# A change to a kernel

A Trainium2 kernel in raw Bass. Each change is traced through the code before it is run; then its result is given, and at the end why.

## The inputs

From the reference program:

~~~python
D_MODEL = 1024
BATCH = 1
SEQ = 1024
DEPTH = 1
DEC_BATCH = 8
DEC_SEQ = 4
PAST_LEN = 8192
PAGE_SIZE = 128
HGRN_KD = 128
HGRN_HEADS = D_MODEL // HGRN_KD
HGRN_VD = D_MODEL // HGRN_HEADS
HGRN_K = HGRN_HEADS * HGRN_KD
HGRN_V = HGRN_HEADS * HGRN_VD
CHUNK = 16
CONV_DIM = D_MODEL
CONV_WIDTH = 31
D_FF = -(-8 * D_MODEL // (3 * 256)) * 256
EPS = 1e-6
IN_SIZES = (HGRN_K, HGRN_K, HGRN_V, HGRN_V, CONV_DIM, CONV_DIM, D_MODEL, D_MODEL)
IN_COLS = sum(IN_SIZES)
IN_SPLITS = tuple(int(s) for s in np.cumsum(IN_SIZES)[:-1])
kernel_name = "hgrn2_conformer_gated_hybrid_step"
_drawn_inputs = setup_inputs
def setup_inputs(seed: int = 0) -> dict:
    key = jax.random.key(seed)
    ks = jax.random.split(key, 24)
    f32 = jnp.float32
    nrm = lambda k, shape, s: jax.random.normal(k, shape, f32) * s
    d = D_MODEL
    return {
        "x_prompt": nrm(ks[0], (BATCH, SEQ, d), 1.0),
        "x_sample": nrm(ks[1], (DEC_BATCH, DEC_SEQ, d), 1.0),
        "state_hgrn": nrm(ks[2], (DEPTH, DEC_BATCH, HGRN_HEADS, HGRN_KD, HGRN_VD), 0.5),
        "state_conv": nrm(ks[3], (DEPTH, DEC_BATCH, CONV_WIDTH - 1, CONV_DIM), 0.5),
        "c_prompt": nrm(ks[4], (BATCH, d), 1.0),
        "c_sample": nrm(ks[5], (DEC_BATCH, d), 1.0),
        "w_ada": nrm(ks[6], (DEPTH, d, 6 * d), 0.5 * d ** -0.5),
        "b_ada": nrm(ks[7], (DEPTH, 6 * d), 0.02),
        "norm_mix_w": 1.0 + nrm(ks[8], (DEPTH, d), 0.02),
        "w_in": nrm(ks[9], (DEPTH, d, IN_COLS), d ** -0.5),
        "b_in": nrm(ks[10], (DEPTH, IN_COLS), 0.02),
        "lb_logits": nrm(ks[11], (DEPTH + 1, HGRN_K), 1.0),
        "hgrn_norm_w": 1.0 + nrm(ks[12], (DEPTH, HGRN_V), 0.02),
        "conv_dw_w": nrm(ks[13], (DEPTH, CONV_WIDTH, CONV_DIM), CONV_WIDTH ** -0.5),
        "conv_dw_b": nrm(ks[14], (DEPTH, CONV_DIM), 0.02),
        "conv_ln_w": 1.0 + nrm(ks[15], (DEPTH, CONV_DIM), 0.02),
        "conv_ln_b": nrm(ks[16], (DEPTH, CONV_DIM), 0.02),
        "w_out": nrm(ks[17], (DEPTH, HGRN_V + CONV_DIM, d), (HGRN_V + CONV_DIM) ** -0.5),
        "norm_ffn_w": 1.0 + nrm(ks[18], (DEPTH, d), 0.02),
        "w_ffn_in": nrm(ks[19], (DEPTH, d, 2 * D_FF), d ** -0.5),
        "w_ffn_out": nrm(ks[20], (DEPTH, D_FF, d), D_FF ** -0.5),
        "norm_final_w": 1.0 + nrm(ks[21], (d,), 0.02),
    }
def setup_inputs(seed=0):
    import zlib
    import numpy as np
    out = dict(_drawn_inputs(seed))
    spreads = {}
    factors = {'norm_mix_w': 2.902,
     'hgrn_norm_w': 8.0,
     'conv_dw_b': 8.0,
     'conv_ln_w': 8.0,
     'conv_ln_b': 8.0,
     'norm_ffn_w': 8.0,
     'norm_final_w': 2.747}
    for name, (base, spread) in spreads.items():
        noise = np.random.default_rng([zlib.crc32(name.encode()), seed]).standard_normal(out[name].shape)
        drawn = base * np.exp(spread * noise) if base else spread * noise
        out[name] = __import__('jax').numpy.asarray(drawn.astype(out[name].dtype))
    for name, factor in factors.items():
        out[name] = (out[name] * factor).astype(out[name].dtype)
    return out
~~~

## The kernel

This version passes the check below. Parts that the changes do not touch are left out, as marked.

~~~python
import itertools
from contextlib import ExitStack
import concourse.bass as bass
from concourse import mybir
F32, F32R, I32 = mybir.dt.float32, mybir.dt.float32r, mybir.dt.int32
ACT = mybir.ActivationFunctionType
ALU = mybir.AluOpType
ds = bass.ds
P = 128
D = 1024
NJ = D // P
TP = 1024
NS, LS = 8, 4
TS = NS * LS
T = TP + TS
G, GW = 3, T // 3
NC = TP // P
LV = 7
HB = P // 2
TAPS = 31
HIST = TAPS - 1
UT = HIST + T
US = HIST + LS
FF = 2816
NF = FF // P
NSEQ = 1 + NS
EPS = 1e-6
SQ, SF, SV, SOG, SA, SB, SGA, SGB = range(8)
ORDER = (SB, SA, SV, SQ, SF, SOG, SGA)
NT = len(ORDER)
SH1, SC1, G1, SH2, SC2, G2 = range(6)
NADA = 4
V_BIN, V_MIX, V_HN, V_DWB, V_LNW, V_LNB, V_FFN, V_FIN = 0, 64, 72, 80, 88, 96, 104, 112
NVA = 120
V_ADA, V_LB0, V_LB1 = NVA, NVA + 48, NVA + 56
NVB = 64
V_DW = NVA + NVB
NDW = TAPS * NJ
NVEC = V_DW + NDW
N_VT0, N_VT1, N_MISC, N_DG, N_LV = range(5)
(N_SATT, N_KT0, N_KT1, N_KTS, N_KV0, N_KV1, N_O0, N_O1, N_OS, N_KVS0, N_KVS1, N_OT0, N_OT1, N_OT2) = range(11, 25)
NFILL = 25
BAND, LVB = 32, 5
SLOTS = 4
N_ADA1 = N_LV + 4
ADA_AT = {N_MISC: 0, N_SATT: 1}
ADA_BACK = {N_ADA1: 0, N_KTS: 1}
ACT_FILLS = (N_VT0, N_VT1, N_KT0, N_KT1, N_O0, N_O1, N_OS)
ADA_COL, BACK_COL = 384, 368
NREADY = LV + 2
R_START, R_LEVEL, R_VBLK = 1, 2, LV + 2
SAMPLE_SLOT, SAMPLE_SLOT0 = 10, 17
TAP_SLOT, TAP_SLOT0 = 11, 9
# ... lines 54 to 60 stand in the diff
LAST_AT = {step: n for n, step in enumerate(LAST)}
LAST_AFTER = (1, 3, 5, 7, 7)
LOW_AT = tuple(range(0, 30, 5)) + (30,)
R_X2 = REC7 + len(LAST)
R_Y = R_X2 + 2 * G
R_Y_GRP = 1 + 1 + 2 * 3
ZT = NT * NJ
Z_OUT = ZT + NJ
B_FFN = Z_OUT + 2 * G * NJ
T_FFN = Z_OUT + G * NJ
OUT_K = (8, 8, NF - 16)
B_OUT = tuple(B_FFN + 2 * NF + 3 * NJ * g for g in range(G))
T_OUT = tuple(T_FFN + NF + NJ * g for g in range(G))
X2_AT = {1: 0, 5: 1}
X2_BESIDE = {1: {0: 0, 1: 1}, 2: {1: 0, 4: 1}}
PEELED0 = 6
KH = NJ // 2
PRODUCTS = 7
P_A11, P_S2, P_S1, P_S3, P_A12, P_S4, P_A22 = range(PRODUCTS)
C_S2, C_S3, C_T1, C_G2, C_U1 = range(1, 6)
C_READS = 5
BANK_OF = (0, 1, 3, 2, 0, 3, 2)
FIRST_IN_BANK = (P_A11, P_S2, P_S1, P_S3)
TAIL0_AT = {1: 0, 3: 1, 7: 2, 8: 3, 9: 4, 10: 5, 11: 6, 12: 7}
STORE0_AT = {9: 0, 11: 1, 13: 2}
SCALE0_AT = {3: (0, 1), 4: (2, 3), 5: (4, 5), 6: (6, 7)}
TAIL1_AT = {(0, 1): 0, (1, 2): 1, (2, 2): 2, (3, 0): 3, (3, 2): 4, (4, 0): 5, (4, 2): 6, (5, 0): 7}
COPY1_AT = {(2, 1): 2, (2, 2): 3, (3, 1): 4, (3, 2): 5, (4, 1): 6, (4, 2): 7}
SCALE1_AT = {(1, 1): range(0, NJ // 2), (2, 0): range(NJ // 2, NJ)}
TURN_AT = {(5, 2): 0, (6, 0): 1, (6, 1): 2, (6, 2): 3, (7, 0): 4, (7, 1): 5, (7, 2): 6}
BACK_AT = tuple(range(f, min(f + 3, NF)) for f in range(0, NF, 3))
T_HI_AT = {(1, 0): 0, (2, 0): 1, (3, 0): 2, (4, 0): 3}
T_LOW_AT = {(2, 0): 0, (3, 0): 1, (4, 0): 2, (5, 0): 3}
BACK_SLOT = {(2, 0): 0, (3, 0): 1, (4, 0): 2, (4, 1): 3, (5, 1): 4, (6, 0): 5, (7, 0): 6, (7, 1): 7}
SUM_AT = {(4, 1): (0, 1), (5, 1): (2, 3)}
FIRST_AT = {(1, 2): "a21", (2, 1): "a22", (2, 2): "a11", (3, 1): "a12"}
CHUNKS = tuple((c * P, min(P, GW - c * P)) for c in range((GW + P - 1) // P))
N_TURNS = 2 * (NC + 1)
WADA = 4
FIRST_STEPS = tuple((kt, b) for kt in range(NJ - 2) for b in range(2)) + tuple(
    (kt, b) for b in range(2) for kt in range(NJ - 2, NJ))
HALF_PROMPT = (slice(0, TP // 2), slice(TP // 2, TP))
HIST_SLOT = 2 * SLOTS
FOLD_COL = 2 * P
M2 = 2 * NJ
MBUF = 7
M_FIRST = (6, 7, 12, 13, 4, 5, 14, 15, 10, 11, 8, 9, 0, 1, 2, 3)
M_AT = {1: range(16, 19), 2: range(19, 22), 3: range(22, 25), 4: range(25, 28), 5: range(28, 30), 6: range(30, 32),
        **{n: range(2 * n + 16, 2 * n + 18) for n in range(8, 16)}}
LN_EARLY = 12
LN_AT = {0: range(12, 16), 5: range(16, 18), 6: range(18, 20), 7: range(20, 24)}
RESIDUAL_AT = {0: (1,), 4: (2,), 5: (3,), 10: (4,), 11: (5,)}
ROW_PARTS = ((0, 512), (512, 512), (1024, TS))
class Idx:
    def __init__(self, n, i=None, per=0):
        assert per % 2 == 0
        self.n, self.i, self.per = n, i, per
    def __add__(self, m):
        return Idx(self.n + m, self.i, self.per)
    @property
    def v(self):
        return self.n if self.i is None else self.i * self.per + self.n
    @property
    def half(self):
        return self.n // 2 if self.i is None else self.i * (self.per // 2) + self.n // 2
# ... lines 126 to 173 left out
def program(nc, x_prompt, x_sample, state_hgrn, state_conv, c_prompt, c_sample, w_ada, b_ada, norm_mix_w, w_in, b_in,
# ... lines 175 to 179 left out
    merged = nc.dram_tensor("merged_scratch", (2 * NJ, P, T), F32, kind="Internal").ap()
    xt_dram = nc.dram_tensor("xt_scratch", (NJ, P, T), F32, kind="Internal").ap()
    x2_dram = nc.dram_tensor("x2_scratch", (NJ, P, 2 * GW), F32, kind="Internal").ap()
    hidden_dram = nc.dram_tensor("hidden_scratch", (NF, P, GW), F32, kind="Internal").ap()
    hist_dram = nc.dram_tensor("hist_scratch", (NJ, P, NS * HIST), F32, kind="Internal").ap()
# ... lines 185 to 346 left out
    m_first, m_loaded = [sem(f"m_first{i}") for i in range(M2)], [sem(f"m_loaded{i}") for i in range(MBUF)]
# ... lines 348 to 413 left out
    def rec7(n):
        return Idx(REC7 + LAST_AT[("rec", n)])
    def group(g):
        return slice(g * GW, (g + 1) * GW)
    def merged_at(c):
        g, m = divmod(c, M2)
        raw = x2[:, M_FIRST[c] // 2, group(1 + M_FIRST[c] % 2)] if g == 0 else mbuf[(c - M2) % MBUF][:, :]
        return raw, m_hi[m // NJ][:, m % NJ, group(g)], m_lo[m // NJ][:, m % NJ, group(g)]
    def m_landed(c):
        return (m_first[c], 16) if c < M2 else (m_loaded[(c - M2) % MBUF], 16 * ((c - M2) // MBUF + 1))
# ... lines 424 to 449 left out
    with ctx:
        block = ctx.enter_context(nc.Block())
        @block.sync
        def _(sp):
            def load_block(b, src, n=8):
                wait_apart(sp, met, w_split, 0 if b.i is None and b.n < 2 else (b + (-1)).v)
# ... lines 456 to 532 left out
            def recurrence_io(j, hh, f, before, f_before):
                if before is not None:
# ... lines 535 to 537 left out
                if hh is not None:
# ... lines 539 to 545 left out
            def body(h, t0, f, rec):
                for j in range(NT):
                    first = h.i is None and h.n == 0
                    load_block(t0 + j, win_v[:, :, ds(h.v * P + ORDER[j] * D, P)]) if not (first and j < 4) else None
                    if j == (4 if first else 1):
                        if first:
# ... lines 552 to 557 left out
                        if not rec:
                            load_ada(h, 0)
                    early = h.i is None and h.n < 2
                    recurrence_io(j, h + (-1) if rec else None, f,
# ... lines 562 to 564 left out
            def load_m(c):
                g, m = divmod(c, M2)
# ... lines 567 to 623 left out
            ahead = iter(range(M2, G * M2))
            for c in range(3):
                load_m(next(ahead))
            for n in range(G * NJ):
# ... lines 628 to 631 left out
                for part in RESIDUAL_AT.get(n, ()):
                    sp.wait_ge(m_split, M2)
# ... lines 634 to 636 left out
                for _ in M_AT.get(n, ()):
                    c = next(ahead, None)
                    if c is not None:
# ... lines 640 to 642 left out
            def ffn_out_block(g, n, kk, i=None):
                at_j = n * P if i is None else (i * 2 + n) * P
                load_block(Idx(B_OUT[g] + 3 * n + kk, i, 0 if i is None else 6),
# ... lines 646 to 740 left out
        def _(pe):
# ... lines 742 to 829 left out
            def products(b, outs, n, hi, lo, first, last_block, at_slot=None, slots=(), before_row=None):
                whi, wlo = w_hi[b.par], w_lo[b.par]
                pe.wait_ge(w_split, b.v + 1)
                for kt in range(n):
                    if before_row is not None:
                        before_row(kt)
                    for m, (w, x) in enumerate(((whi, hi), (whi, lo), (wlo, hi))):
                        for g, out in enumerate(outs):
                            last = mm(out, w[:, kt, :], x(kt, g), start=first and kt == 0 and m == 0,
# ... lines 839 to 861 left out
            def small(fill):
                if fill.i is None and fill.n < 2:
# ... lines 864 to 883 left out
            def rec_fill(n, hh, fill, of):
# ... lines 885 to 909 left out
                elif N_LV <= n < N_LV + LV:
                    lv = n - N_LV
# ... lines 912 to 939 left out
                elif n in (N_KV0, N_KV1):
                    read(N_KT0 + n - N_KV0)
                    for c in range(4):
                        cc = c + 4 * (n - N_KV0)
                        last = mm(bank[:, c * P:(c + 1) * P], ktok[:, cc, :], vtok[:, cc, :], start=True, stop=True)
                elif n in (N_O0, N_O1):
                    read(N_KV0 + n - N_O0)
# ... lines 947 to 974 left out
                if n in ADA_AT:
                    last = ada(bank, hh, ADA_AT[n])
                last.then_inc(fill_done, 1)
            def token_sums(bank, row, n):
                for c in range(0, n, P):
                    m = min(P, n - c)
                    last = mm(bank[0:m, c // P:c // P + 1], row[:, c:c + m], ones[:, :], start=True, stop=True)
                return last
            def body(h, t0, f, rec):
                first = h.i is None and h.n == 0
                at = [HIST_SLOT if first else 0]
                def slot():
                    if first and at[0] < HIST_SLOT + 4:
                        hist_turn(at[0] - HIST_SLOT)
                    n = fill_in_slot(at[0])
                    if rec and n is not None:
                        rec_fill(n, h + (-1), f + n, lambda m: f + m)
                    at[0] += 1
                for j in range(2 if first else 0, NT):
                    z_tile(t0 + j, slot, (1, 3, 5, 7))
            heads(pe, body, lambda: None)
            at = [0]
            def last_slot():
                n = at[0] - (at[0] > LAST_PAUSE)
                at[0] += 1
                if n >= len(LAST) or at[0] - 1 == LAST_PAUSE:
                    return
                kind, m = LAST[n]
                fill = Idx(REC7 + n)
                if kind == "rec":
                    rec_fill(m, Idx(NJ - 1), fill, rec7)
                    return
                bank = small(fill)
                if kind == "mu":
                    if m == 0:
                        pe.wait_ge(ysum_ready, NJ)
                    t0, w = ROW_PARTS[m]
                    last = mm(bank[:, 0:w], ones[:, :].to_broadcast([P, P]), ysum[:, t0:t0 + w], start=True, stop=True)
                elif kind == "lnss":
                    pe.wait_ge(ln_added, NJ - 1)
                    last = token_sums(bank, ysum, T)
                else:
                    if m == 0:
                        pe.wait_ge(ln_recip, 1)
                    last = rows_of(bank, *ROW_PARTS[m], rs9)
                last.then_inc(fill_done, 1)
            for j in range(NJ):
                z_tile(Idx(ZT + j), last_slot, LAST_AFTER, j == NJ - 1)
            def x2_fill(g, n):
                bank = small(Idx(R_X2 + 2 * g + n))
                if n == 0:
                    pe.wait_ge(x2_summed, NJ * (g + 1))
                    last = token_sums(bank, ysum[:, group(g)], GW)
                else:
                    pe.wait_ge(x2_recip, g + 1)
                    last = rows_of(bank, 0, GW, rs9)
                last.then_inc(fill_done, 1)
            for n in range(G * NJ):
                g, j = divmod(n, NJ)
                pe.wait_ge(*zfree(Idx(Z_OUT + n - 2)))
                for kk in range(2):
# ... lines 1036 to 1042 stand in the diff
                bank = small(Idx(fill + n))
                if n == 0:
                    pe.wait_ge(x3_summed, NJ * (g + 1))
                    last = token_sums(bank, ysum, GW)
                elif n == 1:
                    pe.wait_ge(y_recip, g + 1)
                    last = rows_of(bank, 0, GW, rs9)
                else:
                    if n == 2:
                        pe.wait_ge(*evac(Idx(fill + 1)))
                    (c0, m), hf = CHUNKS[(n - 2) // 2], n % 2
                    for j in range(4):
                        last = tr(bank[0:m, j * P:(j + 1) * P], x2[:, 4 * hf + j, g * GW + c0:g * GW + c0 + m], P)
                last.then_inc(fill_done, 1)
            def in_tile(f, x2_beside=None):
                t = Idx(T_FFN + f.n, f.i, f.per)
                pe.wait_ge(*zfree(t + (-2)))
                for kk in range(2):
                    products(Idx(B_FFN + 2 * f.n + kk, f.i, 2 * f.per), [Z[t.par][:, kk, 0:GW]], NJ,
                             lambda kt, _: h2_hi[:, kt, group(0)], lambda kt, _: h2_lo[:, kt, group(0)], True, True)
                    if kk == 1 and x2_beside is not None:
                        x2_fill(G - 1, x2_beside)
            pe.wait_ge(h2_ready, NJ)
            for f in range(PEELED0):
                in_tile(Idx(f), X2_AT.get(f))
            with pe.Fori(PEELED0 // 2, NF // 2) as i:
                for n in range(2):
                    in_tile(Idx(n, i, 2))
            def ffn_out(g, n, i=None, beside=None):
                per = 0 if i is None else 2
                t = Idx(T_OUT[g] + n, i, per)
                a_hi, a_lo = (act_hi, act_lo) if g < G - 1 else (act2_hi, act2_lo)
                pe.wait_ge(*zfree(t + (-2)))
                if g == 1 and i is None and n < 2:
                    pe.wait_ge(*read(NF - 1, C_G2 if n else C_T1))
                for kk in range(3):
                    products(Idx(B_OUT[g] + 3 * n + kk, i, 3 * per), [Z[t.par][:, 0, 0:GW]],
                             OUT_K[kk], lambda kt, _: a_hi[:, 8 * kk + kt, :],
                             lambda kt, _: a_lo[:, 8 * kk + kt, :], kk == 0, kk == 2,
                             None if beside is None else (lambda: beside(kk)), () if beside is None else (4,),
                             before_row=(lambda kt: pe.wait_ge(a_ready, NF * g + 8 * kk + kt + 1)) if n == 0 else None)
            with pe.Fori(0, NJ // 2) as i:
                for n in range(2):
                    ffn_out(0, n, i)
            def operand(pos, kt):
                low_rows, high_rows = kt, KH + kt
                return {P_A11: (h2_hi[:, low_rows, group(1)], h2_lo[:, low_rows, group(1)]),
                        P_S2: (h2_hi[:, high_rows, group(0)], h2_lo[:, high_rows, group(0)]),
                        P_S1: (h2_hi[:, low_rows, group(0)], h2_lo[:, low_rows, group(0)]),
                        P_S3: (h2_hi[:, low_rows, group(2)], h2_lo[:, low_rows, group(2)]),
                        P_A12: (h2_hi[:, high_rows, group(1)], h2_lo[:, high_rows, group(1)]),
                        P_S4: (h2_hi[:, high_rows, group(2)], h2_lo[:, high_rows, group(2)]),
                        P_A22: (t4_hi[kt][:, :], t4_lo[kt][:, :])}[pos]
            def product(p, pos):
                out = pair_bank(p, pos)
                fresh = pos in FIRST_IN_BANK
                for kt in range(KH):
                    x_hi, x_lo = operand(pos, kt)
                    w_h, w_l = q_hi[pos][:, kt, :], q_lo[p % 2][pos][:, kt, :]
                    mm(out, w_h, x_hi, start=fresh and kt == 0, stop=False, skip_group_check=not fresh)
                    mm(out, w_h, x_lo, start=False, stop=False, skip_group_check=not fresh)
# ... lines 1104 to 1172 left out
        def _(dve):
# ... lines 1174 to 1282 left out
            def rec_evac(n, hh, fill):
# ... lines 1284 to 1302 left out
                elif n == N_MISC:
                    if not (hh.i is None and hh.n == 0):
# ... lines 1305 to 1313 left out
                elif N_LV <= n < N_LV + LVB:
                    lv = n - N_LV
# ... lines 1316 to 1323 left out
                elif N_LV <= n < N_LV + LV:
                    lv = n - N_LV
# ... lines 1326 to 1338 left out
                elif n in (N_KV0, N_KV1):
                    if n == N_KV1:
                        wait(dve, state_stored, hh.v * 16)
                    for c in range(4):
                        cc = c + 4 * (n - N_KV0)
# ... lines 1344 to 1394 left out
            def samples_terms(h):
                dve.wait_ge(hist_loaded, (h.v + 1) * 16)
                wait(dve, gate_ready, h.v)
                first = us[:, :, 0:LS]
                windows = bass.AP(tensor=first.tensor, offset=first.offset, ap=[*first.ap, [1, TAPS]])
# ... lines 1400 to 1415 left out
            def channel_sum(h):
                y = at_head(yb, h.v - 1)
                st.settle()
                if h.i is None and h.n == 1:
# ... lines 1420 to 1422 left out
            def tile_read(j, h, t0):
                t = t0 + j
                kind = ORDER[j]
                if kind == SA:
# ... lines 1427 to 1432 left out
                elif kind in (SQ, SOG):
                    dve.wait_ge(sig_ready, h.v * 2 + (1 if kind == SQ else 2))
                    out = q if kind == SQ else tb
                    st.tell(V.scalar_tensor_tensor(g3(out[:, :]), z3(t.par), column(V_BIN + kind * NJ, h.v),
                                                   g3(tb[:, :]), ALU.add, ALU.mult), *zfree(t))
                elif kind == SF:
# ... lines 1439 to 1442 left out
            def body(h, t0, fl, rec):
                taps = iter(range(TAPS))
                hh = h + (-1)
                first = h.i is None and h.n == 0
                samples_at, taps_at = (SAMPLE_SLOT0, TAP_SLOT0) if first else (SAMPLE_SLOT, TAP_SLOT)
                for j in range(NT):
                    if not (first and j == 0):
# ... lines 1450 to 1452 left out
                    for s in range(SLOTS):
                        slot = SLOTS * j + s
                        n = fill_in_slot(slot)
                        if n == 0 and rec and h.i is None:
                            dve.wait_ge(masks_ready, 1)
                        if rec and n is not None:
                            rec_evac(n, hh, fl + n)
                        if rec and slot == GATE_SLOT:
                            gate_product(h, t0)
                        if rec and slot == SUM_SLOT:
                            channel_sum(h)
                        if first and HIST_SLOT <= slot < HIST_SLOT + 4:
# ... lines 1465 to 1472 left out
                        if slot >= taps_at:
                            if h.i is None and slot == taps_at:
                                dve.wait_ge(xt_first if first else xt_stored, 16)
                            for tap in itertools.islice(taps, 1 if first and slot in SLOW_SLOTS else 2):
# ... lines 1477 to 1497 left out
                dve.wait_ge(ln_sig, n + 1)
                st.tell(V.scalar_tensor_tensor(y, y, vec[:, V_LNB + j:V_LNB + j + 1], ln_temp(n), ALU.add, ALU.mult),
                        ln_done, n + 1)
            def merged_low(c):
                raw, m_h, m_l = merged_at(c)
                dve.wait_ge(m_hi_ready, c + 1)
                st.tell(V.tensor_tensor(m_l, raw, m_h.bitcast(F32), ALU.subtract), m_split, c + 1)
            to_centre, to_add = iter(()), iter(())
            to_scale, to_silu = iter(range(G * NJ)), iter(range(G * NJ))
            after = {("rec", N_O0): (4, 0), ("rec", N_O1): (4, 0), ("rec", N_OS): (8, 0), ("lnr", 2): (0, 4),
                     ("rec", N_KVS0): (4, 0), ("rec", N_KVS1): (4, 0), ("rec", N_OT0): (0, 4), ("rec", N_OT1): (0, 4)}
            def gated_first(j):
                c = NJ + j
                if j < 6:
                    dve.wait_ge(*m_landed(c))
                    own = merged_at(c)[0]
                else:
                    dve.wait_ge(*zfree(Idx(ZT + j)))
                    own = tab[j % 2][:, 0:GW]
                st.tell(V.tensor_tensor(merged_at(c)[0], own, yb[:, j, group(0)], ALU.mult), m_prod, j + 1)
            for n, (kind, m) in enumerate(LAST):
                fill = Idx(REC7 + n)
                bank = R[fill.par]
                if n in LOW_AT:
                    low(Idx(ZT + 1 + LOW_AT.index(n)))
                if kind == "rec":
                    rec_evac(m, h7, fill)
                    if m == N_DG:
                        gate_product(Idx(NJ), Idx(ZT))
                    if m == N_MISC:
                        channel_sum(Idx(NJ))
                    for j in (next(to_centre, None),):
                        if j is not None:
                            centre(j)
                    if m >= N_LV:
                        for j in (next(to_add, None),):
                            if j is not None:
                                add_square(j - 1)
                else:
                    dve.wait_ge(fill_done, fill.n + 1)
                if kind == "mu":
                    t0, w = ROW_PARTS[m]
                    st.tell(V.tensor_scalar(murow[:, t0:t0 + w], bank[:, 0:w], 1.0 / D, None, ALU.mult),
                            *evac(fill))
                    if m == 2:
                        dve.wait_ge(ysum_ready, NJ)
                        to_centre, to_add = iter(range(NJ)), iter(range(NJ + 1))
                elif kind == "lnss":
                    st.do(V.tensor_scalar(ms9[:, 0:NC], bank[:, 0:NC], 1.0 / D, EPS, ALU.mult, ALU.add))
                    st.tell(V.tensor_scalar(ms9[0:TS, NC:NC + 1], bank[0:TS, NC:NC + 1], 1.0 / D, EPS, ALU.mult,
                                            ALU.add), *evac(fill))
                elif kind == "lnr":
                    t0, w = ROW_PARTS[m]
                    st.tell(V.tensor_copy(ysum[:, t0:t0 + w], bank[:, 0:w]), *evac(fill))
                scales_now, silus_now = after.get((kind, m), (0, 0))
                for _ in range(scales_now):
                    scale(next(to_scale))
                for _ in range(silus_now):
                    silu(next(to_silu))
            low(Idx(Z_OUT))
            scales(SC2, V_FFN)
# ... lines 1559 to 1577 stand in the diff
                row = mod[:, ds(sec * NJ + j, 1), :].rearrange("p o s -> p (o s)")
                prompt = (out[:, 0:n], psum[:, 0:n], row[:, 0:1], base[:, 0:n], ALU.mult, ALU.add)
                if t1 <= TP:
                    return [lambda: V.scalar_tensor_tensor(*prompt)]
                so, sb, s = seqs(out[:, n:n + TS]), seqs(base[:, n:n + TS]), seqs(psum[:, n:n + TS])
                tmp = seqs(rowtmp[:, 0:TS])
                return [lambda: V.scalar_tensor_tensor(*prompt),
                        lambda: V.tensor_tensor(tmp, s, per_seq(row[:, 1:NSEQ]), ALU.mult),
                        lambda: V.tensor_tensor(so, sb, tmp, ALU.add)]
            rowtmp = attc[:, 0, :]
            def mean_squares(bank, parts, div, fill):
                dve.wait_ge(fill_done, fill + 1)
                for n, (m, cols) in enumerate(parts):
                    ins = V.tensor_scalar(ms9[0:m, cols], bank[0:m, cols], 1.0 / div, EPS, ALU.mult, ALU.add)
                    st.do(ins) if n < len(parts) - 1 else st.tell(ins, *evac(Idx(fill)))
            THREE = ((P, slice(0, 2)), (GW - 2 * P, slice(2, 3)))
            def x2_evac(g, n):
                fill = R_X2 + 2 * g + n
                if n == 0:
                    mean_squares(R[fill % 2], THREE, D, fill)
                    return
                dve.wait_ge(fill_done, fill + 1)
                st.tell(V.tensor_copy(ysum[:, group(g)], R[fill % 2][:, 0:GW]), *evac(Idx(fill)))
            def x2_add(n):
                dve.wait_ge(x2_squared, n + 1)
                st.tell(V.tensor_tensor(ysum[:, group(n // NJ)], ysum[:, group(n // NJ)], tab[n % 2][:, 0:GW], ALU.add),
                        x2_summed, n + 1)
            dve.wait_ge(w_split, Z_OUT + 2)
            for n in range(G * NJ):
                g, j = divmod(n, NJ)
                low(Idx(Z_OUT + 2 * n + 2))
# ... lines 1609 to 1615 stand in the diff
                low(Idx(Z_OUT + 2 * n + 3))
                if j in X2_BESIDE.get(g, {}):
                    x2_evac(g - 1, X2_BESIDE[g][j])
                t = Idx(Z_OUT + n)
                dve.wait_ge(block_done, Z_OUT + 2 * n + 2)
                dve.wait_ge(xr_loaded[n // (NJ // 2)], 16)
                a, b = g * GW, (g + 1) * GW
                todo = gated_add(x2[:, j, a:b], x2[:, j, a:b], Z[n % 2][:, 0, 0:GW], G1, j, a, b)
                for m, make in enumerate(todo):
# ... lines 1625 to 1630 stand in the diff
                if n == 0:
                    mean_squares(R[fill % 2], THREE, D, fill)
                    return
                dve.wait_ge(fill_done, fill + 1)
                if n == 1:
                    for j in half:
                        x = x2[:, j, g * GW:(g + 1) * GW]
                        ins = V.scalar_tensor_tensor(x, x, vec[:, V_FIN + j:V_FIN + j + 1], R[fill % 2][:, 0:GW],
                                                     ALU.mult, ALU.mult)
                        st.do(ins) if j < NJ - 1 else st.tell(ins, *evac(Idx(fill)))
                    return
                c, hf = (n - 2) // 2, n % 2
                m = CHUNKS[c][1]
                if hf == 0:
                    wait(dve, y_staged, 16 * (len(CHUNKS) * g + c))
                st.tell(V.tensor_copy(ystage[0:m, hf * 512:(hf + 1) * 512], R[fill % 2][0:m, :]), *evac(Idx(fill)))
            def tail_recip(g):
                dve.wait_ge(y_root, g + 1)
                st.do(V.reciprocal(rs9[:, 0:2], rs9[:, 0:2]))
                st.tell(V.reciprocal(rs9[0:GW - 2 * P, 2:3], rs9[0:GW - 2 * P, 2:3]), y_recip, g + 1)
            def in_tile(f, first=False):
                t = Idx(T_FFN + f.n, f.i, f.per)
                b = Idx(B_FFN + 2 * f.n, f.i, 2 * f.per)
                count = f.v + 1
                sg, a = (buf[:, f.par * GW:(f.par + 1) * GW] for buf in (ta, tb))
                low(b + 2)
                if first:
                    x2_add(G * NJ - 1)
                dve.wait_ge(g_sig, count)
                st.do(V.tensor_tensor(sg, sg, Z[t.par][:, 0, 0:GW], ALU.mult))
                dve.wait_ge(block_done, (b + 2).v)
                st.settle()
                st.tell(V.tensor_tensor(a, sg, Z[t.par][:, 1, 0:GW], ALU.mult), *zfree(t))
                low(b + 3)
                dve.wait_ge(a_hi_ready, count)
                st.tell(V.tensor_tensor(at_hidden(act_lo, f), a, at_hidden(act_hi, f).bitcast(F32), ALU.subtract),
                        a_ready, count)
            def clear_sums():
                st.settle()
                st.do(V.memset(ysum[:, 0:GW], 0.0))
            dve.wait_ge(h2_ready, NJ)
            clear_sums()
            for n in range(PEELED0):
                in_tile(Idx(n), n == 0)
                if n in X2_AT:
                    x2_evac(G - 1, X2_AT[n])
            st.restart()
            with dve.Fori(PEELED0 // 2, NF // 2) as i:
                for n in range(2):
                    in_tile(Idx(n, i, 2))
                st.restart()
            def ffn_out(g, n, i, final, beside, after=None):
                per = 0 if i is None else 2
                j = Idx(n, i, per)
                b = Idx(B_OUT[g] + 3 * n, i, 3 * per)
                t = Idx(T_OUT[g] + n, i, per)
                for kk in range(3):
                    if not (final and 3 * n + kk + 2 >= 3 * NJ):
                        low(b + (kk + 2), OUT_K[(kk + 2) % 3])
                    beside(kk)
# ... lines 1691 to 1702 left out
                if after is not None:
                    after()
                count = j.v + NJ * g + 1
                if g == G - 1 and i is None and n == NJ - 1:
# ... lines 1707 to 1739 left out
            for n in range(NJ):
                def between(kk):
                    if (n, kk) in T_LOW_AT:
                        t_low(T_LOW_AT[n, kk])
                    for m in SUM_AT.get((n, kk), ()):
# ... lines 1745 to 1759 left out
            def tail_step(p):
                n = TAIL0_AT.get(p)
                for j in SCALE0_AT.get(p, ()):
# ... lines 1763 to 1853 left out
        def _(act):
            A = nc.scalar.activation
            def hi(b, n=8):
                act.wait_ge(*loaded(b))
                if not (b.i is None and b.n < 2):
# ... lines 1859 to 1891 left out
            def tile_read(kind, h, t, before):
                if not (t.i is None and t.n < 0):
                    act.wait_ge(block_done, t.v + 1)
                z, bias = z3(t.par), column(V_BIN + kind * NJ, h.v)
                if kind == SB:
                    wait(act, gate_ready, h.v)
                    A(g3(tb[:, :]), z, ACT.Sigmoid, bias=bias).then_inc(zfree(t)[0], 1)
                elif kind == SV:
                    if before is not None:
                        act.wait_ge(fill_done, (before + N_MISC).v + 1)
                    A(g3(v[:, :]), z, ACT.Identity, bias=bias).then_inc(zfree(t)[0], 1)
                elif kind == SQ:
                    act.wait_ge(u_ready, h.v + 1)
                    A(g3(tb[:, :]), z, ACT.Sigmoid, bias=bias).then_inc(sig_ready, 1)
                elif kind == SF:
                    act.wait_ge(samples_done, h.v + 1)
                    A(g3(ta[:, :]), z, ACT.Sigmoid, bias=bias).then_inc(zfree(t)[0], 1)
                elif kind == SOG:
                    act.wait_ge(*zfree(t + (-2)))
                    A(g3(tb[:, :]), z, ACT.Sigmoid, bias=bias).then_inc(sig_ready, 1)
                elif kind == SGA:
# ... lines 1913 to 1919 left out
            def fill_read(n, hh, fill):
# ... lines 1921 to 1923 left out
                if n in (N_VT0, N_VT1, N_KT0, N_KT1):
                    out, c = (vtok, 4 * (n - N_VT0)) if n < N_LV else (ktok, 4 * (n - N_KT0))
# ... lines 1926 to 1940 left out
                    last = A(own, own, ACT.Identity, scale=ors[:, c:c + 1])
                last.then_inc(o_scaled, 1)
            def body(h, t0, f, rec):
                for j in range(NT):
                    if not (h.i is None and h.n == 0 and j == 0):
                        hi(t0 + (j + 1))
                    if j:
                        tile_read(ORDER[j - 1], h, t0 + (j - 1), f if rec else None)
                    elif rec:
                        tile_read(SGA, h + (-1), t0 + (-1), None)
                    if j == 3 and rec:
                        spread(h + (-1), f + (N_LV + LVB - 1))
                    if j == 5 and rec:
                        scale(h + (-1))
                    for s in range(SLOTS * j, SLOTS * (j + 1)):
                        n = fill_in_slot(s)
                        if rec and n in ACT_FILLS:
                            fill_read(n, h + (-1), f + n)
            heads(act, body, lambda: None)
            vq = (v, q)
            h7 = Idx(NJ - 1)
            def gate_b(n):
                t = Idx(ZT + n)
                act.wait_ge(block_done, t.n + 1)
                if n == 0:
                    act.wait_ge(gate_ready, NJ)
                wait(act, gb_stored[n % 2], 16 * (n // 2))
                A(g3(tab[n % 2][:, :]), z3(t.par), ACT.Sigmoid, bias=column(V_BIN + SGB * NJ, n)) \
                    .then_inc(zfree(t)[0], 1)
            def ln_square(j):
                act.wait_ge(centred, j + 1)
                wait(act, ln_added, j - 2)
                if j == 1:
                    act.wait_ge(*evac(rec7(N_LV)))
                A((v, f)[j % 2][:, :] if j else ysum[:, :], yb[:, j, :], ACT.Square).then_inc(ln_squared, 1)
            def ln_apply(n):
                j, cols = n % NJ, group(n // NJ)
                act.wait_ge(ln_scaled, n + 1)
                wait(act, ln_done, n - 5 if n < LN_EARLY else n - 3)
                A(ln_temp(n), yb[:, j, cols], ACT.Sigmoid, bias=vec[:, V_LNB + j:V_LNB + j + 1]).then_inc(ln_sig, 1)
            def merged_hi(c):
                g, m = divmod(c, M2)
                if c == 0:
                    act.wait_ge(*evac(rec7(N_OT2)))
                if c == 2:
                    act.wait_ge(state_stored, 16 * NJ)
                    act.wait_ge(s0_stored, 16 * NJ)
                if m < NJ:
                    act.wait_ge(*m_landed(c))
                else:
                    act.wait_ge(m_prod, NJ * g + m - NJ + 1)
                raw, m_h, _ = merged_at(c)
                A(m_h, raw, ACT.Copy).then_inc(m_hi_ready, 1)
            for j in range(NJ):
                hi(Idx(ZT + j + 1))
                if j == 0:
                    tile_read(SGA, Idx(NJ - 1), Idx(ZT - 1), None)
                else:
                    gate_b(j - 1)
                if j == 0:
                    fill_read(N_VT0, h7, rec7(N_VT0))
                    fill_read(N_VT1, h7, rec7(N_VT1))
                if j == 1:
                    for n in range(2):
                        ln_square(n)
                if j == 2:
                    for n in range(2, 6):
                        ln_square(n)
                if j == 3:
                    spread(h7, rec7(N_LV + LVB - 1))
                    for n in range(6, NJ):
                        ln_square(n)
                    fill_read(N_KT0, h7, rec7(N_KT0))
                    fill_read(N_KT1, h7, rec7(N_KT1))
                if j == 4:
                    fill_read(N_O0, h7, rec7(N_O0))
                    fill_read(N_O1, h7, rec7(N_O1))
                    for n in range(0, 4):
                        ln_apply(n)
                if j == 5:
                    fill_read(N_OS, h7, rec7(N_OS))
                    for n in range(4, 8):
                        ln_apply(n)
                    scale(h7)
# ... lines 2025 to 2033 stand in the diff
                hi(Idx(Z_OUT + 2 * n + 2))
                for c in M_AT.get(n, ()):
                    merged_hi(c)
                if n == 0:
                    for i in range(2):
                        act.wait_ge(gb_stored[i], 16 * NJ // 2)
                for m in LN_AT.get(n, ()):
                    ln_apply(m)
                hi(Idx(Z_OUT + 2 * n + 3))
                act.wait_ge(*zfree(Idx(Z_OUT + n)))
                wait(act, x2_summed, n - 1)
                A(tab[n % 2][:, 0:GW], x2[:, n % NJ, group(n // NJ)], ACT.Square).then_inc(x2_squared, 1)
            def tail_root(g):
                act.wait_ge(*evac(Idx(R_Y + R_Y_GRP * g)))
                root(((P, slice(0, 2)), (GW - 2 * P, slice(2, 3))), y_root)
            def in_tile(f):
                t = Idx(T_FFN + f.n, f.i, f.per)
                b = Idx(B_FFN + 2 * f.n, f.i, 2 * f.per)
                sg, a = (buf[:, f.par * GW:(f.par + 1) * GW] for buf in (ta, tb))
                hi(b + 2)
                A(sg, Z[t.par][:, 0, 0:GW], ACT.Sigmoid).then_inc(g_sig, 1)
                hi(b + 3)
                act.wait_ge(*zfree(t))
                A(at_hidden(act_hi, f), a, ACT.Copy).then_inc(a_hi_ready, 1)
            act.wait_ge(x2_summed, G * NJ - 1)
            with act.Fori(0, NF // 2) as i:
                for n in range(2):
                    in_tile(Idx(n, i, 2))
            def ffn_out(g, n, final, beside):
                b, t = Idx(B_OUT[g] + 3 * n), Idx(T_OUT[g] + n)
                for kk in range(3):
                    if not (final and 3 * n + kk + 2 >= 3 * NJ):
                        hi(b + (kk + 2), OUT_K[(kk + 2) % 3])
                    beside(kk)
                act.wait_ge(*zfree(t))
                if g == 1 and n == 1:
                    act.wait_ge(a2_stored[0], 16 * NF // 2)
                if g == 1 and n == 0:
                    act.wait_ge(a_ready, 2 * NF)
                A(tb[:, n % 2 * GW:(n % 2 + 1) * GW], x2[:, n, g * GW:(g + 1) * GW], ACT.Square).then_inc(x3_squared, 1)
            def t_high(n):
                act.wait_ge(t_ready, 4 if n == 1 else n + 1)
                if n < 2:
                    act.wait_ge(block_done, B_OUT[0])
                if n < 3:
                    rows, cols = t_slices(n)
                    A(h2_hi[:, rows, cols], t_raw(n), ACT.Copy).then_inc(t_hi_ready, 1)
                    return
                for kt in range(KH):
                    last = A(t4_hi[kt][:, :], t4_sum[kt][:, :], ACT.Copy)
                last.then_inc(t_hi_ready, 1)
            def q_high(p, pos):
                q = OPERAND[pos]
                if q in ("s1", "s2", "s3", "s4"):
                    act.wait_ge(q_summed, 4 * p + int(q[1]))
                else:
                    act.wait_ge(*raw_in(p, q))
                if p:
                    act.wait_ge(*done(p - 1, pos))
                A(q_hi[pos][:, :, :], raw[p % 2][q][:, :, :], ACT.Copy).then_inc(q_hi_ready, 1)
# ... lines 2094 to 2121 left out
            for p in range(NF):
# ... lines 2123 to 2138 left out
                if TAIL0_AT.get(p, 0) > 1:
# ... lines 2140 to 2192 left out
        def _(pool):
# ... lines 2194 to 2289 left out
            def gated(c):
                g, m = divmod(c, M2)
# ... lines 2292 to 2299 left out
            def gated_group(g):
                for j in range(NJ):
                    gated(M2 * g + NJ + j)
# ... lines 2303 to 2368 left out
def kernel(**inputs):
# ... lines 2370 to 2374 left out
    for name in _INS:
        a = _np.ascontiguousarray(inputs[name])
        arrays[f"in_{name}_dram"] = a
        args.append(nc.dram_tensor(f"in_{name}_dram", a.shape, F32, kind="ExternalInput").ap())
    for n, shape in enumerate(_OUTS):
        args.append(nc.dram_tensor(f"out_{n}_dram", shape, F32, kind="ExternalOutput").ap())
# ... lines 2381 to 2383 left out
~~~

## The check

Each version is built for the chip and then run in the instruction-level simulator with its race detector on. The run must end, and the outputs must be finite and agree with the reference within bounds. A version can fail by a data race, a semaphore race, a deadlock, NaN or inf, wrong values, a read of memory that it has not written, or a refusal by the build. The simulator fills memory that was never written with NaN and refuses most reads of bytes that still belong to an earlier tile.

## Change 1, to the kernel above

~~~diff
--- before.py
+++ after.py
@@ -54,7 +54,8 @@
 GATE_SLOT, SUM_SLOT = N_DG, N_LV + 2
 SLOW_SLOTS = (9, 10, 11, 16, 17, 18, 19)
 REC7 = NFILL * (NJ - 1)
-LAST = ([("rec", n) for n in range(N_LV)] + [("mu", n) for n in range(3)] + [("rec", n) for n in range(N_LV, N_KV0)]
+LAST = ([("rec", n) for n in range(N_LV)] + [(kind, n + first) for n in range(3) for kind, first in (
+            ("mu", 0), ("rec", N_LV))] + [("rec", n) for n in range(N_LV + 3, N_KV0)]
         + [("lnss", 0), ("rec", N_KV0), ("rec", N_KV1), ("lnr", 0), ("rec", N_O0), ("rec", N_O1), ("lnr", 1),
            ("rec", N_OS), ("lnr", 2)] + [("rec", n) for n in range(N_KVS0, NFILL)])
 LAST_PAUSE = 29
@@ -1036,7 +1037,7 @@
                     fill = X2_BESIDE.get(g, {}).get(j) if kk == 1 else None
                     products(Idx(Z_OUT + 2 * n + kk), [Z[n % 2][:, 0, 0:GW]], NJ,
                              lambda kt, _: m_hi[kk][:, kt, group(g)], lambda kt, _: m_lo[kk][:, kt, group(g)],
-                             kk == 0, kk == 1, lambda: x2_fill(g - 1, fill), () if fill is None else (5,),
+                             kk == 0, kk == 1, lambda: x2_fill(g - 1, fill), () if fill is None else (7,),
                              (lambda kt: pe.wait_ge(m_split, M2 * g + NJ * kk + kt + 1)) if j == 0 else None)
             def tail_fill(g, n):
                 fill = R_Y + R_Y_GRP * g
@@ -1559,19 +1560,20 @@
             st.settle()
             st.do(V.memset(ysum[:, :], 0.0))
             st.settle()
-            for j in range(4):
+            for j in range(2):
                 gated_first(j)
             dve.wait_ge(h_group_read, 1)
             for c in range(NJ):
                 merged_low(c)
-            for j in range(4, 7):
+            for j in range(2, 7):
                 gated_first(j)
             for c in range(NJ, NJ + 4):
                 merged_low(c)
             low(Idx(Z_OUT + 1))
+            for c in range(NJ + 4, M2 - 1):
+                merged_low(c)
             gated_first(NJ - 1)
-            for c in range(NJ + 4, M2):
-                merged_low(c)
+            merged_low(M2 - 1)
             dve.wait_ge(block_done, Z_OUT)
             def gated_add(out, base, psum, sec, j, t0, t1):
                 n = min(t1, TP) - t0
@@ -1609,7 +1611,8 @@
                 if n:
                     st.settle()
                     x2_add(n - 1)
-                for c in M_AT.get(n, ()):
+                merged_now = M_AT.get(n, ())
+                for c in merged_now[:-1]:
                     merged_low(c)
                 for m in LN_AT.get(n, ()):
                     silu(m)
@@ -1625,6 +1628,8 @@
                     st.settle()
                     ins = make()
                     st.do(ins) if m < len(todo) - 1 else st.tell(ins, *zfree(t))
+                for c in merged_now[-1:]:
+                    merged_low(c)
             st.restart()
             def tail_evac(g, n, half=None):
                 fill = R_Y + R_Y_GRP * g + n
@@ -2025,9 +2030,11 @@
                     for n in range(8, 12):
                         ln_apply(n)
                 if j == 7:
-                    for c in range(M2 - 1):
+                    for c in range(NJ + 4):
                         merged_hi(c)
             hi(Idx(Z_OUT + 1))
+            for c in range(NJ + 4, M2 - 1):
+                merged_hi(c)
             gate_b(NJ - 1)
             merged_hi(M2 - 1)
             for n in range(G * NJ):
~~~

### Trace

1. Hunks in order.
 - `LAST` becomes rec 0-3, then mu0, rec4, mu1, rec5, mu2, rec6, then rec 7-14, with the tail as before. It touches fill numbering, the `R` banks by parity, `LAST_AT`, and DVE's `to_centre`/`to_add` timing.
 - In the out projection, the x2 fill's slot moves from `(5,)` to `(7,)` (PE, small bank).
 - DVE after the fills: `gated_first`/`merged_low` are regrouped (`m_prod`, `m_split`).
 - DVE `M_AT` loop: the last `merged_low` of a trip moves behind the gated add that releases Z.
 - ACT: `merged_hi` 12-14 moves from j == 7 to behind `hi(Idx(Z_OUT + 1))`.

2. Index table. N_LV = 4, N_SATT = 11, N_KT0 = 12, N_KT1 = 13, N_KTS = 14, N_KV0 = 15.
 - Old: 4 mu0, 5 mu1, 6 mu2, 7 rec4, 8 rec5, 9 rec6, 10 rec7.
 - New: 4 mu0, 5 rec4, 6 mu1, 7 rec5, 8 mu2, 9 rec6, 10 rec7, 11 rec8, 14 rec11, 15 rec12, 17 rec14, 18 lnss.
 - The length stays 25 + 3 + 1 + 3 = 32, so `R_X2 = REC7 + len(LAST)` is unchanged. From rec6 on every position is unchanged. Names resolved through `rec7(n)` follow the new table.

3. Do the swapped fills keep their banks in step? PE walks `LAST[n]` with `fill = Idx(REC7 + n)`, and DVE walks the same list with the same fill. Producer and consumer therefore agree on `R[fill.par]` for 4 to 9. None of rec4, rec5, rec6 is in `ACT_FILLS`, so the evacuator of those fills remains DVE. The body of `small` is left out, but the mapping itself is consistent.

4. When do the centring steps run now? DVE sets `to_centre, to_add = iter(range(NJ)), iter(range(NJ + 1))` only on mu with `m == 2`, and takes one `next(to_centre, None)` per "rec" entry.
 - Old: mu2 at 6, so centre(0) at 7, centre(1) at 8, centre(2) at 9, centre(3) at 10.
 - New: rec4 at 5 and rec5 at 7 find the empty iterator. mu2 is at 8, centre(0) at 9 and centre(1) at 10. Centring is two entries later: centre(5) at 14, centre(6) at 15, centre(7) at 16.

5. Does the late end reach lnss? add_square(7) is called with j = 8, the ninth rec after mu2: rec6 is j = 0, so rec14 (index 17) is j = 8. PE's lnss at 18 does `pe.wait_ge(ln_added, NJ - 1)`, and DVE's entry for lnss is also 18, after add_square(7). That end is in order.

6. Who waits for centring? ACT, in its loop over j, runs:
 - j = 0: `hi(Idx(ZT + 1))`, the SGA read, fill reads VT0 and VT1.
 - j = 1: `hi(Idx(ZT + 2))`, `gate_b(0)`, then `ln_square(0)` and `ln_square(1)`.
 - j = 2: `hi(Idx(ZT + 3))`, `gate_b(1)`, `ln_square(2..5)`.
 - j = 3: `hi(Idx(ZT + 4))`, and so on.
`ln_square(j)` begins with `act.wait_ge(centred, j + 1)`. For `ln_square(1)` that is centred >= 2, met by centre(1). ACT's queue is strict FIFO per the Trainium skill, and a wait in its stream precedes everything later, so `hi(Idx(ZT + 3))` is not issued until centre(1) has completed.

7. What precedes centre(1) on DVE? At the top of each entry: `if n in LOW_AT: low(Idx(ZT + 1 + LOW_AT.index(n)))`, with `LOW_AT = (0, 5, 10, 15, 20, 25, 30)`. At n = 10 the index is 2, so `low(Idx(ZT + 3))` runs before `rec_evac(7, ...)` and before `centre(1)`. The body of `low` is left out. It prepares the low part of block ZT + 3, `w_lo[b.par]`, which is the weight less its high part. The pair shown in full has the same shape: `merged_low` waits `m_hi_ready` and subtracts `m_h`. The low part cannot be formed until ACT's `hi` of that block has produced the high part.

8. Closing the ring with numbers:
 - DVE at n = 10 is in `low(ZT + 3)`, needing ACT's `hi(ZT + 3)`.
 - ACT is at j = 1 in `ln_square(1)`, needing centred >= 2. Only centre(0) has run (n = 9), so centred is 1.
 - centre(1) is on DVE at n = 10, behind that `low`.
Both engines stop for ever. Could another place run centre(1) earlier? The mu branch is printed and only writes murow and builds the iterators, and the rec branch takes exactly one per entry. In the old order centre(1) ran at n = 8, two entries ahead of `low(ZT + 3)`, so the ring was open.

9. Would the ring depend on timing? No. Each link is program order on one engine plus one wait, so every schedule stops there. PE is then starved too: z tile ZT + 3 needs its `w_split` count.

10. Other LOW_AT points: `low(ZT + 4)` at 15 needs ACT past `ln_square(5)`, that is centre(5) at 14, so this one would hold with one entry to spare. `low(ZT + 5)` at 20 needs ACT past `ln_square(7)`, centre(7) at 16. Only n = 10 breaks.

11. The merged regrouping. ACT at j = 7 runs merged_hi 0-11. c = 8..11 need m_prod 1..4, so gated_first(2) and (3) are needed, and DVE issues these after merged_low(0..7), which ask only for m_hi 0-7. Then `low(Z_OUT + 1)` follows merged_low(11), and ACT's `hi(Z_OUT + 1)` follows merged_hi(11). merged 12-14 need m_prod 7, already issued by DVE. `gated_first(7)` needs `gate_b(7)`, which ACT runs after merged_hi(14). No ring here.

12. The `M_AT` move. In trip n = 6 the last c is 31, while PE first waits for `m_split` of group 1 at n = 8, so the later low is still ahead. In the x2 slot move, DVE's `x2_evac` stands after `low(Z_OUT + 2n + 3)`, the block that kk = 1 needs, so PE can reach slot 7.

13. Forecast: the run should stop in the last head's z tiles, with DVE in the low part of block ZT + 3 and ACT in `ln_square(1)`. It is certain on every schedule and lies ahead of every other changed region. The unseen body of `low` is one link taken from its role and not from a printed line.

Verdict before the run: it deadlocks (chance of passing: 4 in 100).

### Result

The version deadlocked.

~~~text
DeadlockException: Deadlock detected!
simulate(): machine quiescent with 53 timeline(s) still parked — deadlock:
  core 0 I-13268: parked on SemWait { wait: SyncWait { sync_type: semaphore, id: 102, ant_name: Some("w_hi_ready"), wait_mode: sem_ge_imm, wait_value: Some(60), wait_reg: None }, receive_overhead_ns: 7 }
  core 0 I-16297: parked on SemWait { wait: SyncWait { sync_type: semaphore, id: 178, ant_name: Some("centred"), wait_mode: sem_ge_imm, wait_value: Some(2), wait_reg: None }, receive_overhead_ns: 4 }
  core 0 I-18164: parked on SemWait { wait: SyncWait { sync_type: semaphore, id: 109, ant_name: Some("fill_evac1"), wait_mode: sem_ge_imm, wait_value: Some(97), wait_reg: None }, receive_overhead_ns: 35 }
[cut]
~~~

## Trying a fix

Steps 6 to 8 found this ring: `w_hi_ready` 60 is DVE's `low(Idx(ZT + 3))`, `centred` 2 is ACT's `ln_square(1)`; the message is cut after `fill_evac1` 97. Issuing `ln_square(1)` behind `hi(Idx(ZT + 3))` opens it and leaves the new `LAST` order intact.

~~~diff
--- before.py
+++ after.py
@@ -2007,8 +2007,7 @@
                     fill_read(N_VT1, h7, rec7(N_VT1))
                 if j == 1:
-                    for n in range(2):
-                        ln_square(n)
+                    ln_square(0)
                 if j == 2:
-                    for n in range(2, 6):
+                    for n in range(1, 6):
                         ln_square(n)
                 if j == 3:
~~~

At j = 1 ACT now needs only centre(0), at entry 9, so `hi(Idx(ZT + 3))` precedes `ln_square(1)`. At entry 11 `add_square(1)` needs that square, behind `gate_b(1)`, whose tile carries fills 5 to 9 and likely needs nothing later from DVE. At 15 `low(Idx(ZT + 4))` needs centre(5), from 14. The main risk is a left-out wait around `N_KT0`, or a buffer shared with `murow`, now that centring ends two entries later. Chance of passing: 77 in 100.

The patched version passed the check.

The run confirms that the ring is gone and that no second fault stops the build or simulation; the patched version was not run on a chip. The patch cures the fault. It gives up issuing `ln_square(1)` ahead of `hi(Idx(ZT + 3))` and `gate_b(1)`. Two centring steps per "rec" entry on DVE would be another place, untried. The forecast's `add_square(1)` wait and fills 5 to 9 rest on left-out bodies.

## Why change 1 failed

The rule comes from the code: each engine's waits stand in its own program order, so a step that a second engine awaits must come before any wait of the first on work that the second engine issues behind its wait for that step. Before the change, centre(1) at entry 8 stood ahead of the `low` at entry 10, and that protected these lines. The Trainium skill states that ScalarE and VectorE queues are strict FIFO, so a chip would hang too (not run).

The trace in hindsight. The forecast was right, and steps 6 to 8 decided it.

Step 10 is false in "with one entry to spare": centre(5) is in entry 14 and `low(ZT + 4)` opens entry 15, so the slack is zero entries. The patched version keeps that order and passes.

Step 7 rested on the left-out body of `low`; the parked `w_hi_ready` wait bears out that reading. Step 3 left the body of `small` open. The patched version keeps the regrouped merged loops and the moved x2 slot, so its pass bears out the conclusions of steps 11 and 12 in the simulator, though no run tested those hunks alone. Step 12 gives a false reason, though: kk = 1 of trip n reads block `Z_OUT + 2 * n + 1`, whose low part DVE made one trip earlier (for n = 0, ahead of the loop), while `low(Idx(Z_OUT + 2 * n + 3))` prepares the block of kk = 1 in trip n + 1.

To carry over. When the order of one engine's stream changes, find where each step that another engine awaits now stands, items that an iterator yields included. Check that the step still comes before any wait of the same engine on work that the other engine issues behind its wait for that step.
